# A change to a kernel

A Trainium2 kernel in raw Bass. Each change is traced through the code before it is run; then its result is given, and at the end why.

## The inputs

From the reference program:

~~~python
D_MODEL = 1024
BATCH = 1
SEQ = 1024
DEPTH = 2
DEC_BATCH = 8
DEC_SEQ = 4
PAST_LEN = 8192
PAGE_SIZE = 128
N_EVEN = (DEPTH + 1) // 2
N_ODD = DEPTH // 2
MLA_HEADS = 8
MLA_NOPE = 64
MLA_ROPE = 32
MLA_V = 64
MLA_Q_LORA = 384
MLA_KV_LORA = 256
MLA_WIDTH = MLA_HEADS * MLA_V
MLA_SCALE = (MLA_NOPE + MLA_ROPE) ** -0.5
ROPE_THETA = 10000.0
S5_GROUPS = 32
S5_GROUP_CH = 16
S5_STATE = 64
S5_WIDTH = S5_GROUPS * S5_GROUP_CH
NSA_HEADS = 16
NSA_KV_GROUPS = 2
NSA_REP = NSA_HEADS // NSA_KV_GROUPS
NSA_HEAD_DIM = 64
NSA_WIDTH = NSA_HEADS * NSA_HEAD_DIM
NSA_KV_WIDTH = NSA_KV_GROUPS * NSA_HEAD_DIM
NSA_BLOCK = 64
NSA_TOPK = 16
NSA_WINDOW = 512
NSA_QCHUNK = 64
NSA_SCALE = NSA_HEAD_DIM ** -0.5
FORCED_BONUS = float(NSA_REP + 1)
Q_BLOCK = 128
EPS = 1e-6
EVEN_SIZES = (MLA_Q_LORA, MLA_KV_LORA, MLA_ROPE, MLA_WIDTH, S5_WIDTH, S5_WIDTH)
EVEN_IN = sum(EVEN_SIZES)
ODD_SIZES = (NSA_WIDTH,) + (NSA_KV_WIDTH,) * 6 + (3 * NSA_HEADS, NSA_WIDTH)
ODD_IN = sum(ODD_SIZES)
~~~

The reference program's inputs, by name, type and shape:

~~~text
x_prompt: float32 [1, 1024, 1024]
x_sample: float32 [8, 4, 1024]
cache_mla: float32 [1, 640, 128, 288]
state_s5: float32 [1, 8, 32, 64, 2]
cache_nsa_kv: float32 [1, 640, 128, 4, 2, 64]
state_nsa_win: float32 [1, 8, 512, 2, 2, 64]
page_table: int32 [8, 64]
norm_even: float32 [1, 1024]
w_in_even: float32 [1, 1024, 2208]
mla_g_q: float32 [1, 384]
mla_g_kv: float32 [1, 256]
mla_w_uq: float32 [1, 384, 8, 96]
mla_w_uk: float32 [1, 256, 8, 64]
mla_w_uv: float32 [1, 256, 8, 64]
s5_lambda_re: float32 [1, 32, 64]
s5_lambda_im: float32 [1, 32, 64]
s5_log_dt: float32 [1, 32]
s5_b_re: float32 [1, 32, 64, 16]
s5_b_im: float32 [1, 32, 64, 16]
s5_c_re: float32 [1, 32, 16, 64]
s5_c_im: float32 [1, 32, 16, 64]
s5_d: float32 [1, 32, 16]
s5_w_glu: float32 [1, 512, 512]
s5_b_glu: float32 [1, 512]
w_out_even: float32 [1, 1024, 1024]
norm_odd: float32 [1, 1024]
w_in_odd: float32 [1, 1024, 2864]
nsa_pe_k: float32 [1, 64, 64]
nsa_pe_v: float32 [1, 64, 64]
nsa_phi1_k: float32 [1, 4096, 64]
nsa_phi2_k: float32 [1, 64, 64]
nsa_phi1_v: float32 [1, 4096, 64]
nsa_phi2_v: float32 [1, 64, 64]
w_out_odd: float32 [1, 1024, 1024]
norm_final: float32 [1024]
~~~

## The kernel

This version passes the check below. Parts that the changes do not touch are left out, as marked.

~~~python
from contextlib import ExitStack
import numpy as np
import concourse.bass as bass
import concourse.mybir as mybir
F32 = mybir.dt.float32
I32 = mybir.dt.int32
ALU = mybir.AluOpType
ACT = mybir.ActivationFunctionType
AX = mybir.AxisListType.X
ds = bass.ds
P = 128
D_MODEL, SEQ, DB, DT = 1024, 1024, 8, 4
NS = DB * DT
NTOK = SEQ + NS
NTILE = SEQ // P
KD = D_MODEL // P
PAST, PAGE = 8192, 128
NPAGE = PAST // PAGE
# ... lines 19 to 21 left out
MH, NOPE, ROPE, MV = 8, 64, 32, 64
QL, KVL = 384, 256
ROW = KVL + ROPE
QD = NOPE + ROPE
# ... lines 26 to 37 left out
KVW = NG * HD
# ... lines 39 to 45 left out
        self.engine, self.sem, self.n = engine, sem, 0
# ... lines 47 to 62 left out
        block = ctx.enter_context(nc.Block())
        @block.sync
        def _(sp):
            sp.dma_start(c["ident"][:], a["c_ident"]).then_inc(s_load, 16)
            sp.dma_start(c["causal"][:], a["c_causal"]).then_inc(s_load, 16)
            sp.dma_start(c["winlow"][:], a["c_winlow"]).then_inc(s_load, 16)
            sp.dma_start(c["pages"][:], a["page_table"].rearrange("b p -> (b p)").unsqueeze(0)).then_inc(s_load, 16)
            sp.wait_ge(s_load, 64)
class TilePrep:
    def __init__(self, nc, c, S, x, h, hT, st, g):
        self.nc, self.c, self.S, self.x, self.h, self.hT, self.st, self.g = nc, c, S, x, h, hT, st, g
# ... lines 74 to 76 left out
        nc, S, st = self.nc, self.S, self.st
# ... lines 78 to 82 left out
        nc, S, st = self.nc, self.S, self.st
# ... lines 84 to 90 left out
        nc, S = self.nc, self.S
        pe.wait_ge(S["rs"], 2)
        for k in range(KD):
            t = nc.tensor.transpose(self.c["bank"][:, k // 4, (k % 4) * n:(k % 4 + 1) * n], self.h[:n, k * P:(k + 1) * P], self.c["ident"][:n, :n])
        t.then_inc(S["T"], 1)
    def turned(self, dve, n):
        nc, S = self.nc, self.S
        dve.wait_ge(S["T"], 1)
        for b in range(2):
            nc.vector.tensor_tensor(self.hT[:, 4 * b:4 * b + 4, :n], self.c["bank"][:, b, :4 * n].rearrange("p (k t) -> p k t", k=4),
                                    self.g[:, 4 * b:4 * b + 4].unsqueeze(2).broadcast_to((P, 4, n)), ALU.mult).then_inc(S["hT"], 1)
    def alone(self, n, src):
        nc, S = self.nc, self.S
        with nc.Block() as block:
            @block.sync
            def _(sp):
                self.load(sp, n, src)
            @block.scalar
            def _(act):
                self.squares(act, n)
            @block.tensor
            def _(pe):
                self.turn(pe, n)
            @block.vector
            def _(dve):
                self.norm(dve, n)
                self.turned(dve, n)
        next_iteration(nc, S.values())
def even_projection(nc, a, d, c, act_t):
    zaT, zbT, cqT, ckvT, krT = (act_t[k] for k in ("zaT", "zbT", "cqT", "ckvT", "krT"))
    bank = c["bank"]
# ... lines 122 to 124 left out
    tiles = [(i, P, i * P) for i in range(NTILE)] + [(NTILE, NS, SEQ)]
    groups = [tiles[3 * x:3 * x + 3] for x in range(3)]
    widths = [sum(n for _, n, _ in tl) for tl in groups]
    with ExitStack() as ctx:
        ctx.callback(nc.all_engine_barrier)
        def sb(name, shape):
            return ctx.enter_context(nc.sbuf_tensor(name, shape, F32))
# ... lines 132 to 150 left out
        S = {n: cleared(nc, ctx, "ev_s_" + n) for n in ["ss", "ms", "sd", "h", "tok", "lowc", "ss2", "ms2", "sd2", "cqn", "rows", "us", "dv"]}
# ... lines 152 to 155 left out
        order = []
# ... lines 157 to 172 left out
        with nc.Block() as block:
# ... lines 174 to 241 left out
            def _(pe):
                ident = c["ident"]
# ... lines 244 to 271 left out
                    nc.tensor.transpose(bank[:QD, f, 3 * n:4 * n], rows[:n, i % NL, ROW - QD:ROW], ident[:n, :n]).then_inc(ST["tr"], 1)
# ... lines 273 to 361 left out
                    V.tensor_copy(krT[NOPE:QD, tok0:tok0 + n], bank[NOPE:QD, f, 3 * n:4 * n]).then_inc(ST["evD"], 1)
                    f = turns.full(dve, ST, ("kv", i))
                    V.tensor_copy(ckvT[:, :, tok0:tok0 + n], bank[:, f, :2 * n].rearrange("p (k t) -> p k t", k=2)).then_inc(ST["evD"], 1)
# ... lines 365 to 371 left out
                    V.tensor_copy(uS[:, e, :, :np_ // CH], bank[:, f, :np_].rearrange("p (k j) -> p j k", j=CH)).then_inc(SF["evD"], 1)
# ... lines 373 to 397 left out
def attention(nc, c, block, S, buf, units, qT, kdim):
    bank = c["bank"]
# ... lines 400 to 428 left out
                t = nc.tensor.transpose(pT_ps[:, b * P:(b + 1) * P], p[:, u % 2, b * P:(b + 1) * P], c["ident"][:])
# ... lines 430 to 451 left out
    def _(act):
        for u in range(n):
            act.wait_ge(S["mx"], u + 1)
            if u >= 2:
                act.wait_ge(S["tr"], u - 1)
                act.wait_ge(S["rd"], u - 1)
            nc.scalar.activation(p[:, u % 2, :width(u)], scores_ps(u)[:, :width(u)], ACT.Exp, bias=nmax[:, u % 2:u % 2 + 1],
                                 accum_out=den[:, u % 2:u % 2 + 1]).then_inc(S["exp"], 1)
            if ("act", u) in side:
                side["act", u](act)
    @block.vector
    def _(dve):
        link = Chain(dve, S["dv"])
        def maximum(u):
# ... lines 466 to 468 left out
            nc.vector.tensor_reduce(nmax[:, u % 2:u % 2 + 1], scores_ps(u)[:, :width(u)], AX, ALU.max, negate=True).then_inc(S["mx"], 1)
        def turned(u):
            dve.wait_ge(S["exp"], u + 1)
# ... lines 472 to 475 left out
            if u >= 2:
                dve.wait_ge(S["pv"], u - 1)
            nc.vector.tensor_copy(pT[:, u % 2, :width(u)], pT_ps[:, :width(u)]).then_inc(S["pT"], 1)
        def out(u):
            dve.wait_ge(S["pv"], u + 1)
# ... lines 481 to 495 left out
def mla_prompt(nc, a, d, c, act_t):
    cqT, ckvT, krT, oa, qlat, qrope = (act_t[k] for k in ("cqT", "ckvT", "krT", "oa", "qlat", "qrope"))
    bank = c["bank"]
    with ExitStack() as ctx:
        ctx.callback(nc.all_engine_barrier)
        def sb(name, shape):
            return ctx.enter_context(nc.sbuf_tensor(name, shape, F32))
# ... lines 503 to 513 left out
        S = {n: cleared(nc, ctx, "mp_s_" + n) for n in ["tab", "w", "pre", "ev"] + ATT_SEMS}
        half = ROPE // 2
        with nc.Block() as block:
            @block.sync
            def _(sp):
                sp.dma_start(cosT[NOPE:QD], a["c_rope_cosT"]).then_inc(S["tab"], 16)
                sp.dma_start(sinT[NOPE:QD], a["c_rope_sinT"]).then_inc(S["tab"], 16)
                sp.wait_ge(S["tab"], 32)
        with nc.Fori(0, MH) as h:
            with nc.Block() as block:
                @block.sync
                def _(sp):
                    uq = a["mla_w_uq"][0].rearrange("(k p) h e -> p k h e", p=P)
                    sp.dma_start(wq[:, :, 0:QD], uq[:, :, ds(h, 1), :].rearrange("p k h e -> p k (h e)")).then_inc(S["w"], 16)
                    for lo, src in ((QD, NOPE + half), (QD + half, NOPE)):
                        sp.dma_start(wq[:, :, lo:lo + half], uq[:, :, ds(h, 1), src:src + half].rearrange("p k h e -> p k (h e)")).then_inc(S["w"], 16)
                    for dst, src in ((wk, a["mla_w_uk"]), (wv, a["mla_w_uv"])):
                        sp.dma_start(dst[:], src[0].rearrange("(k p) h e -> p k h e", p=P)[:, :, ds(h, 1), :].rearrange("p k h e -> p k (h e)")).then_inc(S["w"], 16)
# ... lines 532 to 544 left out
                        t = nc.tensor.transpose(bank[:NOPE, 7, k * P:(k + 1) * P], wk[:, k, :], c["ident"][:])
# ... lines 546 to 555 left out
                def dve_before(dve, link):
                    for j, (t0, n) in enumerate(parts):
# ... lines 558 to 563 left out
                        nc.vector.tensor_tensor(qT[NOPE:QD, t0:t0 + n], rt[NOPE:QD, 0, :n], rt[NOPE:QD, 1, :n], ALU.add).then_inc(S["ev"], 1)
# ... lines 565 to 567 left out
                    nc.vector.tensor_copy(wkT[:].rearrange("p k e -> p (k e)"), bank[:NOPE, 7, 0:2 * P]).then_inc(S["ev"], 1)
                    for j in range(2):
                        dve.wait_ge(S["pre"], 5 + j)
                        nc.vector.tensor_copy(krT[:NOPE, j * 512:(j + 1) * 512], bank[:NOPE, 2 * j, :]).then_inc(S["qk"], 1)
                    dve.wait_ge(S["pre"], 7)
                    link(nc.vector.tensor_copy(qlat[:, :, ds(h, 1), :].rearrange("p k h t -> p k (h t)"), bank[:, 4, 0:2 * NS].rearrange("p (k t) -> p k t", k=2)))
                    nc.vector.tensor_copy(qrope[NOPE:QD, ds(h, 1), :].rearrange("p h t -> p (h t)"), qT[NOPE:QD, SEQ:NTOK]).then_inc(S["qk"], 1)
# ... lines 575 to 583 left out
class Ring:
    def __init__(self, order, size=4, base=0):
        self.size, self.base = size, base
        self.names = [name for name, _ in order]
        self.place = {name: n for n, name in enumerate(self.names)}
        counts = {"D": 0, "A": 0}
        self.emptied = []
        for _, by in order:
            counts[by] += 1
            self.emptied.append((by, counts[by]))
        self.at = 0
    def fill(self, pe, S, name):
        n = self.place[name]
        assert n == self.at
        self.at += 1
        if n >= self.size:
            by, count = self.emptied[n - self.size]
            pe.wait_ge(S["ev" + by], count)
        return self.base + n % self.size
    def full(self, eng, S, name):
        n = self.place[name]
        eng.wait_ge(S["tr"], n + 1)
        return self.base + n % self.size
    def wait_emptied(self, eng, S, name):
        by, count = self.emptied[self.place[name]]
        eng.wait_ge(S["ev" + by], count)
def mla_sample(nc, a, d, c, act_t):
    ckvT, krT, oa, qlat, qrope = (act_t[k] for k in ("ckvT", "krT", "oa", "qlat", "qrope"))
    bank = c["bank"]
    NQ = MH * DT
    GP = 4
    NSG = NPAGE // (4 * GP)
    NN = DB * NSG
    AHEAD = 2
    with ExitStack() as ctx:
        ctx.callback(nc.all_engine_barrier)
        def sb(name, shape):
# ... lines 621 to 632 stand in the diff
        pnT = sb("ms_pnT", [DT, NQ])
# ... lines 634 to 640 stand in the diff
        nM = sb("ms_nM", [P, 1])
        one = sb("ms_one", [1, 1])
        w = sb("ms_w2", [P, NSG])
        wd = sb("ms_wd", [P, NSG])
        oc = sb("ms_oc", [P, KVL + 1])
        rd = sb("ms_rd", [NQ, 1])
        ol = sb("ms_ol", [NQ, KVL])
        olT = sb("ms_olT", [P, 2, MH, DB, DT])
        sel = sb("ms_sel", [P, NQ])
# ... lines 650 to 656 stand in the diff
        def has(b):
            return 0 <= b < DB
        def inside(m):
            return 0 <= m < NN
        steps = range(-2, NN + 4)
# ... lines 662 to 668 stand in the diff
                pair_fills(2 * m + 2)
            if h == 0 and has(b - 1):
                order.append((("nM", b - 1), "D"))
            if inside(m - 1):
                order.append((("pT", m - 1), "A"))
            if h == 1 and has(b):
                order.append((("pn", b), "D"))
            if inside(m + 1):
                pair_fills(2 * m + 3)
            if h == 3 and has(b + 1):
                order.append((("new", b + 1), "D"))
            if h == 3 and has(b):
                order.append((("row", b), "D"))
# ... lines 682 to 686 left out
        ring = Ring(order)
# ... lines 688 to 690 left out
        def fetch(eng, m, g, pages):
            for j, page in enumerate(pages):
                eng.dma_start(pg[:, 4 * GP * (m % NSG) + GP * g + j, :], a["cache_mla"][0, ds(page, 1)].rearrange("a p r -> (a p) r")).then_inc(s_group[4 * (m % NSG) + g], 16)
# ... lines 694 to 696 left out
        with nc.Block() as block:
            @block.sync
            def _(sp):
                def new_rows(b):
                    if b >= 2:
                        sp.wait_ge(S["pv"], NSG * (b - 2) + 1)
                    sp.dma_start(new[:, b % 2, :], a["o_mla_rows_sample"][0, b]).then_inc(S[f"new{b % 2}"], 16)
                for m in range(NN):
                    b, h = divmod(m, NSG)
                    pages = numbers(SP, b * NPAGE + 3 * GP * h, 3 * GP)
                    if m >= NSG:
                        sp.wait_ge(S["pv"], m - NSG + 1)
# ... lines 709 to 719 left out
            def _(pe):
                def turn(r):
                    m, half = divmod(r, 2)
                    for g in range(2):
                        slot = 4 * (m % NSG) + 2 * half + g
                        pe.wait_ge(s_group[slot], 16 * GP * (m // NSG + 1))
                        for k in range(2):
                            f = ring.fill(pe, S, (f"k{k}", r, g))
# ... lines 728 to 753 stand in the diff
                    f = ring.fill(pe, S, ("new", b))
                    o = bank[:NQ, f, 0:DT]
                    for k in range(2):
                        nc.tensor.matmul(o, q[:, b % 2, k, :], ckvT[:, k, SEQ + b * DT:SEQ + (b + 1) * DT], start=k == 0, stop=False)
                    nc.tensor.matmul(o, qr[:QD, b % 2, :], knew[:QD, b % 2, :], start=False, stop=True).then_inc(S["tr"], 1)
                def new_turn(b):
                    pe.wait_ge(S["en"], b + 1)
                    f = ring.fill(pe, S, ("pn", b))
                    nc.tensor.transpose(bank[:DT, f, 0:NQ], sn[:], c["ident"][:NQ, :NQ]).then_inc(S["tr"], 1)
                def probs(m):
                    pe.wait_ge(S["exp"], m + 1)
                    f = ring.fill(pe, S, ("pT", m))
                    for j in range(GP):
                        t = nc.tensor.transpose(bank[:, f, j * P:(j + 1) * P], p[:, m % 2, j * P:(j + 1) * P], c["ident"][:])
                    t.then_inc(S["tr"], 1)
                def values(m):
                    b, h = divmod(m, NSG)
                    ring.wait_emptied(pe, S, ("pT", m))
                    if h == 0:
                        if b >= 1:
                            pe.wait_ge(S["oc"], b)
# ... lines 775 to 781 left out
                    t.then_inc(S["pv"], 1)
                def tail_row(b):
                    pe.wait_ge(S["cm"], b + 1)
                    f = ring.fill(pe, S, ("row", b))
                    nc.tensor.transpose(bank[:1, f, 0:P], cm[:], c["ident"][:]).then_inc(S["tr"], 1)
                def tail_spread(b):
                    pe.wait_ge(S["wx"], b + 1)
                    f = ring.fill(pe, S, ("nM", b))
                    nc.tensor.matmul(bank[:, f, 0:1], row4[:].rearrange("p j r -> p (j r)"), one[:], start=True, stop=True).then_inc(S["tr"], 1)
                def tail_sum(b):
                    pe.wait_ge(S["oc"], b + 1)
                    f = ring.fill(pe, S, ("osum", b))
                    nc.tensor.matmul(bank[:NQ, f, 0:KVL + 1], sel[:], oc[:], start=True, stop=True).then_inc(S["tr"], 1)
# ... lines 795 to 798 left out
                        t = nc.tensor.transpose(bank[:, f, k * NQ:(k + 1) * NQ], ol[:, k * P:(k + 1) * P], c["ident"][:NQ, :NQ])
# ... lines 800 to 824 left out
                        tail_turn(b - 1)
                pe.wait_ge(s_v, 32)
                ring.wait_emptied(pe, S, ("olT", DB - 1))
                f = ring.fill(pe, S, "oa")
                for h in range(MH):
                    for k in range(2):
# ... lines 831 to 836 stand in the diff
                def late(m):
                    nonlocal pages
                    b, h = divmod(m, NSG)
                    if h == 0:
                        pages = numbers(AC, b * NPAGE + 3 * GP * NSG, GP * NSG)
                    if m >= NSG:
                        act.wait_ge(S["pv"], m - NSG + 1)
                    fetch(act, m, 3, pages[GP * h:GP * (h + 1)])
                def latents(r):
                    for g in range(2):
                        f = ring.full(act, S, ("k1", r, g))
# ... lines 848 to 856 stand in the diff
                    if m >= 2:
# ... lines 858 to 864 stand in the diff
                        act.wait_ge(S["pv"], m - 1)
                    nc.scalar.activation(pT[:, m % 2, :], bank[:, f, :], ACT.Copy).then_inc(S["evA"], 1)
                def weights(b):
                    ring.wait_emptied(act, S, ("nM", b))
                    nc.scalar.activation(w[:], nm[:, b % 2, :], ACT.Exp, bias=nM[:], scale=-1.0).then_inc(S["ww"], 1)
                for m in range(AHEAD):
                    late(m)
                for m in steps:
                    b, h = divmod(m, NSG)
# ... lines 874 to 886 left out
            def _(dve):
                link = Chain(dve, S["dv"])
                V = nc.vector
                def latents(r):
                    for g in range(2):
                        f = ring.full(dve, S, ("k0", r, g))
# ... lines 893 to 905 stand in the diff
                    V.tensor_tensor(sn[:], bank[:NQ, f, 0:DT], mask[:], ALU.add).then_inc(S["evD"], 1)
                    ring.wait_emptied(dve, S, ("new", b))
                    link(V.tensor_reduce(nmn[:], sn[:], AX, ALU.max, negate=True))
                def new_turned(b):
                    f = ring.full(dve, S, ("pn", b))
                    V.tensor_copy(pnT[:], bank[:DT, f, 0:NQ]).then_inc(S["evD"], 1)
                def maximum(m):
                    b, h = divmod(m, NSG)
                    dve.wait_ge(S["sc"], m + 1)
                    t = V.tensor_reduce(nm[:, b % 2, h:h + 1], bank[:, 4 + m % 2, :], AX, ALU.max, negate=True)
                    if h == 0:
                        link(t)
                        t = V.tensor_tensor(nm[:NQ, b % 2, 0:1], nm[:NQ, b % 2, 0:1], nmn[:], ALU.min)
                    t.then_inc(S["mx"], 1)
                    if h == NSG - 1:
                        dve.wait_ge(S["mx"], m + 1)
                        V.tensor_reduce(cm[:], nm[:, b % 2, :], AX, ALU.min).then_inc(S["cm"], 1)
                def tail_row(b):
                    f = ring.full(dve, S, ("row", b))
                    V.tensor_reduce(row[:], bank[:1, f, 0:P].rearrange("p (j r) -> p r j", j=4), AX, ALU.min).then_inc(S["evD"], 1)
                    ring.wait_emptied(dve, S, ("row", b))
                    V.tensor_copy(row4[:], row[:].unsqueeze(1).broadcast_to((1, 4, NQ))).then_inc(S["wx"], 1)
                def tail_spread(b):
                    f = ring.full(dve, S, ("nM", b))
                    V.tensor_copy(nM[:], bank[:, f, 0:1]).then_inc(S["evD"], 1)
                def tail_weigh(b):
                    dve.wait_ge(S["ww"], b + 1)
                    dve.wait_ge(S["en"], b + 1)
# ... lines 934 to 940 stand in the diff
                    for h in range(1, NSG):
                        t = V.scalar_tensor_tensor(out=oc[:, 0:KVL], in0=o_ps(h), scalar=w[:, h:h + 1], in1=oc[:, 0:KVL], op0=ALU.mult, op1=ALU.add)
                        if h < NSG - 1:
                            link(t)
                    t.then_inc(S["oc"], 1)
                def tail_scale(b):
                    f = ring.full(dve, S, ("osum", b))
                    link(V.reciprocal(rd[:], bank[:NQ, f, KVL:KVL + 1]))
                    V.tensor_scalar(ol[:], bank[:NQ, f, 0:KVL], rd[:], None, ALU.mult).then_inc(S["evD"], 1)
                def tail_turned(b):
                    f = ring.full(dve, S, ("olT", b))
                    for k in range(2):
                        t = V.tensor_copy(olT[:, k, :, b, :], bank[:, f, k * NQ:(k + 1) * NQ].rearrange("p (h t) -> p h t", h=MH))
                    t.then_inc(S["evD"], 1)
# ... lines 955 to 961 stand in the diff
                    if h == 2 and has(b + 1):
                        queries(b + 1)
                    if inside(m + 1):
                        latents(2 * m + 2)
                    if h == 0 and has(b - 1):
# ... lines 967 to 984 left out
                V.tensor_copy(oa[:NS, NTILE, :], bank[:NS, f, :]).then_inc(S["evD"], 1)
                ring.wait_emptied(dve, S, "oa")
def s5_matrices(nc, a, d, c, m):
    bank = c["bank"]
    with ExitStack() as ctx:
        ctx.callback(nc.all_engine_barrier)
        def sb(name, shape):
            return ctx.enter_context(nc.sbuf_tensor(name, shape, F32))
# ... lines 993 to 1027 left out
        with nc.Block() as block:
# ... lines 1029 to 1047 left out
            def _(pool):
                nc.gpsimd.memset(toep[:], 0.0).then_inc(s_zero, 1)
            @block.scalar
            def _(act):
                act.wait_ge(s_lam, 16 * 6)
                nc.scalar.activation(w[:, 0], ldt[:], ACT.Exp).then_inc(s_act, 1)
                act.wait_ge(s_arg, 1)
                nc.scalar.activation(w[:, 2], w[:, 1], ACT.Exp).then_inc(s_act, 1)
                act.wait_ge(s_arg, 2)
                nc.scalar.activation(m["rot"][:, 1], w[:, 4], ACT.Sin).then_inc(s_act, 1)
                nc.scalar.activation(w[:, 5], w[:, 4], ACT.Sin, scale=0.5).then_inc(s_act, 1)
                load_c(act, 1, "s5_c_im")
# ... lines 1060 to 1064 left out
                        t = nc.tensor.transpose(bank[:, 0, (2 * i + hf) * P:(2 * i + hf + 1) * P], c_in[:, i, hf, :], c["ident"][:])
# ... lines 1066 to 1069 left out
                        t = nc.tensor.transpose(bank[:, 4 * i + k // 4, (k % 4) * P:(k % 4 + 1) * P], xb[:, i, k].rearrange("p j q -> p (j q)"), c["ident"][:])
# ... lines 1071 to 1161 left out
def s5_prompt(nc, a, d, c, m, hlast):
    bank = c["bank"]
    HK = NPAIR // 2
    HG = SG // 2
    out, binT, toep = m["out"], m["binT"], m["toep"]
    with ExitStack() as ctx:
        ctx.callback(nc.all_engine_barrier)
        def sb(name, shape):
            return ctx.enter_context(nc.sbuf_tensor(name, shape, F32))
# ... lines 1171 to 1180 left out
        S = {n: cleared(nc, ctx, "sp_s_" + n) for n in names}
        for hf in range(2):
            k0 = HK * hf
            with nc.Block() as block:
                @block.sync
                def _(sp):
                    for j in range(CH):
                        sp.dma_start(u[SC * j:SC * (j + 1)], d["u"].rearrange("(g q) j k -> q g j k", q=SC)[:, HG * hf:HG * (hf + 1), j, :]).then_inc(S["u"], 16)
                    for q4 in range(4):
                        sp.wait_ge(S["g"], q4 + 1)
                        for i in range(CH):
                            sp.dma_start(d["y"].rearrange("(k r p) i c -> p r k i c", p=SC, r=2)[:, q4 // 2, k0 + 4 * (q4 % 2):k0 + 4 * (q4 % 2) + 4, i, :],
                                         y[SC * i:SC * (i + 1), 4 * q4:4 * q4 + 4, :]).then_inc(S["st"], 16)
                    sp.wait_ge(S["st"], 16 * CH * 4)
# ... lines 1195 to 1217 left out
                def _(act):
                    for q4 in range(4):
                        act.wait_ge(S["y"], q4 + 1)
                        nc.scalar.activation(y[:, 4 * q4:4 * q4 + 4, :].rearrange("p g k -> p (g k)"), bank[:, 4 + q4, :], ACT.Gelu_apprx_tanh).then_inc(S["g"], 1)
# ... lines 1222 to 1267 left out
    bank = c["bank"]
# ... lines 1269 to 1272 left out
        def sb(name, shape):
            return ctx.enter_context(nc.sbuf_tensor(name, shape, F32))
# ... lines 1275 to 1283 left out
        S = {n: cleared(nc, ctx, "ss_s_" + n) for n in names}
        with nc.Block() as block:
            @block.sync
            def _(sp):
                for t4 in range(DT):
                    sp.dma_start(u[LO + SC * t4:LO + SC * (t4 + 1)], d["us"].rearrange("(g q) t b -> q g t b", q=SC)[:, :, t4, :]).then_inc(S["ld"], 16)
                sp.dma_start(st_in[:], a["state_s5"][0].rearrange("b (k r) n c -> (b k) (r n) c", r=2)).then_inc(S["ld"], 16)
                sp.wait_ge(S["g"], 2)
                for t4 in range(DT):
                    sp.dma_start(d["ys"].rearrange("(g p) t b -> p g t b", p=SC)[:, :, t4, :], y[LO + SC * t4:LO + SC * (t4 + 1)]).then_inc(S["st"], 16)
                sp.wait_ge(S["so"], 2)
                sp.dma_start(a["o_s5_state_sample"][0].rearrange("b (k r) n c -> (b k) (r n) c", r=2), st_s[:]).then_inc(S["st"], 16)
                sp.dma_start(a["o_s5_state_prompt"][0, 0].rearrange("(k r) n c -> k (r n) c", r=2), st_p[:]).then_inc(S["st"], 16)
                sp.wait_ge(S["st"], 16 * (DT + 2))
# ... lines 1298 to 1301 left out
                    x = nc.tensor.transpose(bank[:, 0, i * P:(i + 1) * P], st_in[:, :, i], c["ident"][:])
# ... lines 1303 to 1316 left out
                    nc.tensor.transpose(bank[:, 4, i * P:(i + 1) * P], hl[:, i].rearrange("p b k -> p (b k)"), c["ident"][:])
                    x = nc.tensor.transpose(bank[:NPAIR, 5, i * P:(i + 1) * P], hlast[:, i, :], c["ident"][:])
                x.then_inc(S["stt"], 1)
            @block.scalar
            def _(act):
                act.wait_ge(S["y"], 1)
                for r in range(2):
                    nc.scalar.activation(y[LO:P].rearrange("p (k r) b -> p r k b", r=2)[:, r], bank[LO:P, 6 + r, 0:NPAIR * DB].rearrange("p (k b) -> p k b", b=DB),
                                         ACT.Gelu_apprx_tanh).then_inc(S["g"], 1)
# ... lines 1326 to 1347 left out
    bank = c["bank"]
    with ExitStack() as ctx:
        ctx.callback(nc.all_engine_barrier)
        def sb(name, shape):
            return ctx.enter_context(nc.sbuf_tensor(name, shape, F32))
# ... lines 1353 to 1364 left out
        S = {n: cleared(nc, ctx, "eo_s_" + n) for n in names}
        with nc.Block() as block:
            @block.sync
            def _(sp):
                sp.dma_start(wg[:], a["s5_w_glu"][0].rearrange("(k p) n -> p k n", p=P)).then_inc(s_wg, 16)
                sp.dma_start(bg[:], a["s5_b_glu"][0].rearrange("(k p) -> p k", p=P), allow_slow_non_contiguous=True).then_inc(s_wg, 16)
                for k in range(KD):
                    sp.dma_start(wo[:, k], a["w_out_even"][0, k * P:(k + 1) * P, :]).then_inc(s_wo, 16)
# ... lines 1373 to 1375 left out
                def _(sp):
                    sp.wait_ge(s_wg, 32)
                    if j < 2:
                        for i in range(CH):
                            src = d["y"].rearrange("(e p) i k -> p e i k", p=P)[:, :, i, j * 64:(j + 1) * 64]
                            sp.dma_start(gT[:, :, i * 64:(i + 1) * 64], src).then_inc(S["g"], 16)
                    else:
                        sp.dma_start(gT[:, :, 0:NS], d["ys"].rearrange("(e p) t b -> p e (t b)", p=P)).then_inc(S["g"], 16)
                @block.tensor
                def _(pe):
                    pe.wait_ge(S["g"], 16 * (CH if j < 2 else 1))
                    pe.wait_ge(s_wg, 32)
                    for e in range(4):
                        for k in range(4):
                            t = nc.tensor.matmul(bank[:, e, :n], wg[:, k, e * P:(e + 1) * P], gT[:, k, :n], start=k == 0, stop=k == 3)
                        t.then_inc(S["mm"], 1)
                @block.scalar
                def _(act):
                    for e in range(4):
                        act.wait_ge(S["mm"], e + 1)
                        if e >= 2:
                            act.wait_ge(S["dv"], 2 * (e - 1))
                        nc.scalar.activation(sg[:, e % 2, :n], bank[:, e, :n], ACT.Sigmoid, bias=bg[:, e:e + 1]).then_inc(S["sg"], 1)
# ... lines 1399 to 1411 left out
        def iteration(after=None, now=None, before=None):
            with nc.Block() as block:
                @block.sync
                def _(sp):
                    if now:
                        sp.dma_start(x[:now[0]], now[3]).then_inc(S["x"], 16)
                    if before:
                        sp.dma_start(d["x1"][ds(before[1], before[0]), :], x1[:before[0]]).then_inc(S["st"], 16)
                        sp.wait_ge(S["st"], 16)
# ... lines 1421 to 1434 left out
                                t = nc.tensor.transpose(bank[:, 0, k * n:(k + 1) * n], sg[:n, 0, k * P:(k + 1) * P], c["ident"][:n, :n])
                            t.then_inc(S["T"], 1)
                @block.scalar
                def _(act):
                    if after:
                        n, tok0, i = after[:3]
                        nc.scalar.activation(sg[:n, 0, :], oa[:n, ds(i, 1), :].rearrange("p i e -> p (i e)"), ACT.Copy).then_inc(S["T"], 1)
                        if now:
                            act.wait_ge(S["o"], 2)
                        nc.scalar.activation(mixb[:, :, :n], zbT[:, :, ds(tok0, n)], ACT.Copy).then_inc(S["mix"], 1)
# ... lines 1445 to 1463 left out
        iteration(after=prompt(0))
        iteration(after=prompt(1), now=prompt(0))
        with nc.Fori(1, NTILE - 1) as i:
            iteration(after=(P, (i + 1) * P, i + 1), now=prompt(i), before=(P, (i - 1) * P, i - 1))
        iteration(after=sample, now=prompt(NTILE - 1), before=prompt(NTILE - 2))
        iteration(now=sample, before=prompt(NTILE - 1))
        iteration(before=sample)
def odd_projection(nc, a, d, c, o):
    kv, ksT, kwT, gate, kTs = (o[k] for k in ("kv", "ksT", "kwT", "gate", "kTs"))
    bank = c["bank"]
# ... lines 1474 to 1476 left out
    tiles = [(i, P, i * P) for i in range(NTILE)] + [(NTILE, NS, SEQ)]
    groups = [tiles[3 * x:3 * x + 3] for x in range(3)]
    widths = [sum(n for _, n, _ in tl) for tl in groups]
    with ExitStack() as ctx:
        ctx.callback(nc.all_engine_barrier)
        def sb(name, shape):
            return ctx.enter_context(nc.sbuf_tensor(name, shape, F32))
# ... lines 1484 to 1497 left out
        S = {n: cleared(nc, ctx, "op_s_" + n) for n in ["ss", "ms", "sd", "h", "dv"]}
# ... lines 1499 to 1501 left out
        order = []
# ... lines 1503 to 1518 left out
        with nc.Block() as block:
# ... lines 1520 to 1602 left out
            def _(pe):
                ident = c["ident"]
# ... lines 1605 to 1681 left out
                    V.tensor_copy(kv_rows(i, 0, 512), bank[:n, f, :]).then_inc(SK["evD"], 1)
# ... lines 1683 to 1687 left out
                        V.tensor_copy(kwT[:HD, :, tok0:tok0 + n], bank[:HD, f, 2 * n:4 * n].rearrange("p (g t) -> p g t", g=2)).then_inc(ST["evD"], 1)
                    else:
                        V.tensor_copy(kTs[:].rearrange("p j t -> p (j t)"), bank[:, f, 0:2 * n]).then_inc(ST["evD"], 1)
# ... lines 1691 to 1695 left out
                    V.tensor_scalar(qS[:, e % NQS, :widths[x3]], bank[:, f, :widths[x3]], NSA_SCALE, None, ALU.mult).then_inc(SF["evD"], 1)
# ... lines 1697 to 1715 left out
def compress(nc, a, d, c, o):
    kv, kcT, vc, kcp, vcp = (o[k] for k in ("kv", "kcT", "vc", "kcp", "vcp"))
    bank = c["bank"]
    HP = NPAGE // 2
    QP = HP // 2
    NC = 2 * NTILE
    NN = 2 * DB
    NBUF = 3
    with ExitStack() as ctx:
        ctx.callback(nc.all_engine_barrier)
        def sb(name, shape):
            return ctx.enter_context(nc.sbuf_tensor(name, shape, F32))
# ... lines 1728 to 1730 left out
        bias = sb("cm_bias", [P, 1])
        pg = sb("cm_pg", [P, NBUF, HP, 2 * KVW])
# ... lines 1733 to 1736 left out
        S = {n: cleared(nc, ctx, "cm_s_" + n) for n in names}
# ... lines 1738 to 1761 left out
            def _(sp):
                load_weights(sp, 0)
                for n in range(NN):
                    load_half(sp, SP, 0, n)
# ... lines 1766 to 1838 left out
def nsa_prompt(nc, a, d, c, o):
    kv, ksT, kwT, gate, kcp, vcp, oall = (o[k] for k in ("kv", "ksT", "kwT", "gate", "kcp", "vcp", "oall"))
    bank = c["bank"]
    NC = 2 * NTILE
    KQ = HD + 1
    NPS, NST, NPT = 4, 8, 3
    QUAD = 4
    W32 = 32
    with ExitStack() as ctx:
        ctx.callback(nc.all_engine_barrier)
        def sb(name, shape):
            return ctx.enter_context(nc.sbuf_tensor(name, shape, F32))
        qT = sb("np_q", [P, NH, SEQ])
        cmask = sb("np_cmask", [P, NTILE, NC])
        sc = sb("np_sc", [P, QUAD, NTILE, W32])
        cm = sb("np_cm", [P, 3, QUAD, NTILE])
# ... lines 1855 to 1865 left out
        S = {n: cleared(nc, ctx, "np_s_" + n) for n in ["sc", "mx", "exp", "tr", "evA", "evD", "pv", "rd", "o", "cx", "ce", "cp", "dv"]}
# ... lines 1867 to 1877 left out
        per = 2 * NTILE
        at, holder, place, issued = 0, [None] * 4, [], [[] for _ in range(n)]
# ... lines 1880 to 1910 left out
        order = []
# ... lines 1912 to 1926 left out
        ring = Ring(order, 2, 4)
        with nc.Block() as block:
# ... lines 1929 to 1941 left out
            def _(pe):
# ... lines 1943 to 1960 left out
                        t = nc.tensor.transpose(bank[:, f, (b - lo) * P:(b - lo + 1) * P], p[:, u % NPS, b * P:(b + 1) * P], c["ident"][:])
                    t.then_inc(S["tr"], 1)
                def weighted(u, ci):
# ... lines 1964 to 1968 left out
                    slot = (first[u] + ci) % NPT
# ... lines 1970 to 1992 left out
                                t = nc.tensor.transpose(bank[:, f, m * P:(m + 1) * P], sc[:, x, 4 * j:4 * j + 4, :].rearrange("p i n -> p (i n)"), c["ident"][:])
# ... lines 1994 to 2020 left out
            def _(act):
                act.dma_start(qT[HD:KQ], a["c_slope"].unsqueeze(0)).then_inc(s_tab, 16)
                def exponent(u):
# ... lines 2024 to 2028 left out
                    nc.scalar.activation(p[:, u % NPS, :width(u)], scores_ps(u)[:, :width(u)], ACT.Exp, bias=nmax[:, u % NST:u % NST + 1],
                                         accum_out=den[:, u % NST:u % NST + 1]).then_inc(S["exp"], 1)
# ... lines 2031 to 2080 left out
                    V.tensor_reduce(nmax[:, u % NST:u % NST + 1], ps[:, :width(u)], AX, ALU.max, negate=True).then_inc(S["mx"], 1)
# ... lines 2082 to 2129 left out
def nsa_sample(nc, a, d, c, o):
# ... lines 2131 to 2134 left out
    GP = 4
    NU = NPAGE // (2 * GP)
    NN = DB * NU
# ... lines 2138 to 2141 left out
    with ExitStack() as ctx:
        ctx.callback(nc.all_engine_barrier)
        def sb(name, shape):
            return ctx.enter_context(nc.sbuf_tensor(name, shape, F32))
        qall = sb("ns_qall", [P, NR, NS])
        q = sb("ns_q", [P, 2, 2, NQ])
        pg = sb("ns_pg", [P, NPAGE, 2 * KVW])
        kT = sb("ns_kT", [P, 2, 2, 512])
# ... lines 2150 to 2152 left out
        sn = sb("ns_sn", [NQ, 2, 2, DT])
# ... lines 2154 to 2174 left out
        nm = sb("ns_nm", [P, 2, NU])
        nmn = sb("ns_nmn", [NQ, 2])
        gd = sb("ns_gd", [P, 2, NU])
        gdn = sb("ns_gdn", [NQ, 2])
        cm = sb("ns_cm", [P, 1])
# ... lines 2180 to 2185 left out
        oc = sb("ns_oc", [P, HD + 1])
# ... lines 2187 to 2241 left out
        with nc.Block() as block:
# ... lines 2243 to 2262 left out
            def _(pool):
                nc.gpsimd.memset(q[:, 1], 0.0).then_inc(s_zero, 1)
                pool.wait_ge(s_w, 16 * 17)
                for n in range(NN):
                    b, u = divmod(n, NU)
                    pool.wait_ge(S["sel"], b + 1)
                    if b >= 1:
                        pool.wait_ge(S["s"], n - NU + 1)
                    nc.gpsimd.tensor_tensor(comb[:, u, :].rearrange("p (m k) -> p m k", k=BLK), kalibi[:].unsqueeze(1).broadcast_to((P, 8, BLK)),
                                            selp[:, b % 2, u, :].unsqueeze(2).broadcast_to((P, 8, BLK)), ALU.add).then_inc(S["cb"], 1)
# ... lines 2273 to 2361 left out
            def _(pe):
                ident = c["ident"]
# ... lines 2364 to 2642 left out
        def sb(name, shape):
            return ctx.enter_context(nc.sbuf_tensor(name, shape, F32))
# ... lines 2645 to 2660 left out
            def _(sp):
                for k in range(KD):
                    sp.dma_start(wo[:, k], a["w_out_odd"][0, k * P:(k + 1) * P, :]).then_inc(s_w, 16)
                sp.dma_start(gf[:], a["norm_final"].partition_broadcast(P)).then_inc(s_w, 16)
                for b in range(DB):
                    for k in range(3):
                        sp.dma_start(os[DT * b:DT * (b + 1), k], d["os"][b, :, k, :].rearrange("(h t) x -> t h x", t=DT)).then_inc(s_os, 16)
                sp.wait_ge(s_w, 16 * (KD + 1))
                sp.wait_ge(s_os, 16 * 3 * DB)
# ... lines 2670 to 2714 left out
                def _(sp):
                    if now:
                        main_load(sp, now[0], now[1])
                    if after:
                        prep_load(sp, after[0], after[1])
                    if before:
                        final_store(sp, before[0], before[1](sp))
                @block.tensor
                def _(pe):
                    if now:
                        main_products(pe, now[0])
                    if after:
                        prep_turn(pe, after[0])
                @block.scalar
                def _(act):
                    if before:
                        final_squares(act, before[0])
                @block.vector
                def _(dve):
                    link = Chain(dve, S["dv"])
                    if after:
                        prep_gate(dve, after[0], after[2](dve, link))
                    if before:
                        final_norm(dve, link, before[0])
                        dve.wait_ge(S["y"], 1)
                    if now:
                        main_add(dve, now[0])
                    if after:
                        if now:
                            dve.wait_ge(S["mm"], 2)
                        prep_turned(dve, after[0])
# ... lines 2746 to 2765 left out
def build(nc, a):
# ... lines 2767 to 2776 left out
    with ExitStack() as ctx:
        def sb(name, shape, dt=F32):
            return ctx.enter_context(nc.sbuf_tensor(name, shape, dt))
# ... lines 2780 to 2783 left out
        with ExitStack() as even:
# ... lines 2785 to 2788 left out
            with nc.sbuf_tensor("cqT", [P, 3, NTOK], F32, side="right") as act_t["cqT"]:
# ... lines 2790 to 2883 left out
~~~

## The check

Each version is built for the chip and then run in the instruction-level simulator with its race detector on. The run must end, and the outputs must be finite and agree with the reference within bounds. A version can fail by a data race, a semaphore race, a deadlock, NaN or inf, wrong values, a read of memory that it has not written, or a refusal by the build. The simulator fills memory that was never written with NaN and refuses most reads of bytes that still belong to an earlier tile.

## Change 1, to the kernel above

~~~diff
--- before.py
+++ after.py
@@ -621,12 +621,14 @@
             return ctx.enter_context(nc.sbuf_tensor(name, shape, F32))
         pg = sb("ms_pg", [P, NPAGE, ROW])
         kT = sb("ms_kT", [P, 3, 2, 2, 512])
-        rT = sb("ms_rT", [P, 3, 2, 512])
+        pk = sb("ms_pk", [P, 2, 4, GP * ROPE])
+        rT = sb("ms_rT", [P, 2, 512])
         p = sb("ms_p", [P, 2, 512])
         pT = sb("ms_pT", [P, 2, 512])
         mask = sb("ms_mask", [NQ, DT])
         q = sb("ms_q", [P, 2, 2, NQ])
         qr = sb("ms_qr", [P, 2, NQ])
+        qr4 = sb("ms_qr4", [P, 2, GP, NQ])
         knew = sb("ms_knew", [P, 2, DT])
         new = sb("ms_new", [DT, 2, ROW])
         sn = sb("ms_sn", [NQ, DT])
@@ -634,7 +636,7 @@
         nm = sb("ms_nm", [P, 2, NSG])
         nmn = sb("ms_nmn", [NQ, 1])
         gd = sb("ms_gd", [P, 2, NSG])
-        gdn = sb("ms_gdn", [NQ, 1])
+        gdn = sb("ms_gdn", [NQ, 2])
         cm = sb("ms_cm", [P, 1])
         row = sb("ms_row", [1, NQ])
         row4 = sb("ms_row4", [1, 4, NQ])
@@ -650,7 +652,7 @@
         wv = sb("ms_wv", [P, 2, MW])
         s_w = cleared(nc, ctx, "ms_s_w")
         s_v = cleared(nc, ctx, "ms_s_v")
-        names = ["new0", "new1", "q", "tr", "evD", "evA", "sc", "mx", "exp", "en", "pv", "dv", "cm", "wx", "ww", "oc", "zero", "fin"]
+        names = ["new0", "new1", "q", "tr", "evD", "evA", "sc", "mx", "exp", "en", "pv", "dv", "cm", "wx", "ww", "oc", "zero", "fin", "pk"]
         S = {n: cleared(nc, ctx, "ms_s_" + n) for n in names}
         s_group = [cleared(nc, ctx, f"ms_s_group{i}") for i in range(4 * NSG)]
         SP, AC = mybir.EngineType.SP, mybir.EngineType.Activation
@@ -662,7 +664,9 @@
         order = []
         def pair_fills(r):
             for g in range(2):
-                order.extend([(("k0", r, g), "D"), (("k1", r, g), "A"), (("r", r, g), "AD"[g])])
+                order.extend([(("k0", r, g), "D"), (("k1", r, g), "A")])
+            if r % 2:
+                order.append((("r", r // 2), "D"))
         for m in steps:
             b, h = divmod(m, NSG)
             if inside(m + 1):
@@ -728,26 +732,29 @@
                             for j in range(GP):
                                 t = nc.tensor.transpose(bank[:, f, j * P:(j + 1) * P], pg[:, GP * slot + j, k * P:(k + 1) * P], c["ident"][:])
                             t.then_inc(S["tr"], 1)
-                        f = ring.fill(pe, S, ("r", r, g))
-                        for j in range(GP):
-                            t = nc.tensor.transpose(bank[:QD, f, j * P:(j + 1) * P], pg[:, GP * slot + j, ROW - QD:ROW], c["ident"][:])
+                    if half:
+                        pe.wait_ge(S["pk"], 4 * (m + 1))
+                        f = ring.fill(pe, S, ("r", m))
+                        for g in range(4):
+                            t = nc.tensor.transpose(bank[:, f, g * P:(g + 1) * P], pk[:, m % 2, g, :], c["ident"][:])
                         t.then_inc(S["tr"], 1)
                 def score(m):
                     b = m // NSG
                     for r in (2 * m, 2 * m + 1):
                         for g in range(2):
-                            for part in ("k0", "k1", "r"):
+                            for part in ("k0", "k1"):
                                 ring.wait_emptied(pe, S, (part, r, g))
+                    ring.wait_emptied(pe, S, ("r", m))
                     if m >= 2:
                         pe.wait_ge(S["exp"], m - 1)
-                    for k in range(3):
+                    for k in range(2):
                         for x in range(4):
                             r, g = 2 * m + x // 2, x % 2
-                            o = bank[x * NQ:(x + 1) * NQ, 4 + m % 2, :]
-                            if k < 2:
-                                t = nc.tensor.matmul(o, q[:, b % 2, k, :], kT[:, r % 3, g, k, :], start=k == 0, stop=False)
-                            else:
-                                t = nc.tensor.matmul(o, qr[:QD, b % 2, :], rT[:QD, r % 3, g, :], start=False, stop=True)
+                            nc.tensor.matmul(bank[x * NQ:(x + 1) * NQ, 4 + m % 2, :], q[:, b % 2, k, :], kT[:, r % 3, g, k, :], start=k == 0, stop=False)
+                    for j in range(GP):
+                        for x in range(4):
+                            o = bank[x * NQ:(x + 1) * NQ, 4 + m % 2, j * P:(j + 1) * P]
+                            t = nc.tensor.matmul(o, qr4[:, b % 2, j, :], rT[:, m % 2, x * P:(x + 1) * P], start=False, stop=j == GP - 1)
                     t.then_inc(S["sc"], 1)
                 def new_scores(b):
                     pe.wait_ge(S["q"], b + 1)
@@ -831,6 +838,15 @@
                         t = nc.tensor.matmul(bank[:NS, f, h * MV:(h + 1) * MV], olT[:, k, h].rearrange("p b t -> p (b t)"), wv[:, k, h * MV:(h + 1) * MV],
                                              start=k == 0, stop=k == 1)
                 t.then_inc(S["tr"], 1)
+            @block.gpsimd
+            def _(pool):
+                for m in range(NN):
+                    for g in range(4):
+                        slot = 4 * (m % NSG) + g
+                        pool.wait_ge(s_group[slot], 16 * GP * (m // NSG + 1))
+                        if m >= 2:
+                            pool.wait_ge(S["tr"], ring.place["r", m - 2] + 1)
+                        nc.gpsimd.tensor_copy(pk[:, m % 2, g, :].rearrange("p (j r) -> p j r", r=ROPE), pg[:, GP * slot:GP * (slot + 1), KVL:ROW]).then_inc(S["pk"], 1)
             @block.scalar
             def _(act):
                 pages = None
@@ -848,9 +864,6 @@
                         if r >= 3:
                             act.wait_ge(S["sc"], (r - 3) // 2 + 1)
                         nc.scalar.activation(kT[:, r % 3, g, 1, :], bank[:, f, :], ACT.Copy).then_inc(S["evA"], 1)
-                        if g == 0:
-                            f = ring.full(act, S, ("r", r, g))
-                            nc.scalar.activation(rT[:QD, r % 3, 0, :], bank[:QD, f, :], ACT.Copy).then_inc(S["evA"], 1)
                 def exponent(m):
                     b, h = divmod(m, NSG)
                     act.wait_ge(S["mx"], m + 1)
@@ -858,7 +871,7 @@
                         act.wait_ge(S["tr"], ring.place["pT", m - 2] + 1)
                     nc.scalar.activation(p[:, m % 2, :], bank[:, 4 + m % 2, :], ACT.Exp, bias=nm[:, b % 2, h:h + 1], accum_out=gd[:, b % 2, h:h + 1]).then_inc(S["exp"], 1)
                     if h == 0:
-                        nc.scalar.activation(sn[:], sn[:], ACT.Exp, bias=nm[:NQ, b % 2, 0:1], accum_out=gdn[:]).then_inc(S["en"], 1)
+                        nc.scalar.activation(sn[:], sn[:], ACT.Exp, bias=nm[:NQ, b % 2, 0:1], accum_out=gdn[:, b % 2:b % 2 + 1]).then_inc(S["en"], 1)
                 def probs(m):
                     f = ring.full(act, S, ("pT", m))
                     if m >= 2:
@@ -893,13 +906,18 @@
                         if r >= 3:
                             dve.wait_ge(S["sc"], (r - 3) // 2 + 1)
                         V.tensor_copy(kT[:, r % 3, g, 0, :], bank[:, f, :]).then_inc(S["evD"], 1)
-                        if g:
-                            f = ring.full(dve, S, ("r", r, g))
-                            V.tensor_copy(rT[:QD, r % 3, 1, :], bank[:QD, f, :]).then_inc(S["evD"], 1)
+                    if r % 2:
+                        m = r // 2
+                        f = ring.full(dve, S, ("r", m))
+                        if m >= 2:
+                            dve.wait_ge(S["sc"], m - 1)
+                        V.tensor_copy(rT[:, m % 2, :], bank[:, f, :]).then_inc(S["evD"], 1)
                 def queries(b):
                     for k in range(2):
                         V.tensor_copy(q[:, b % 2, k, :].rearrange("p (h t) -> p h t", t=DT), qlat[:, k, :, b * DT:(b + 1) * DT])
                     V.tensor_copy(knew[NOPE:QD, b % 2, :], krT[NOPE:QD, SEQ + b * DT:SEQ + (b + 1) * DT])
+                    for j in range(4):
+                        V.tensor_copy(qr4[ROPE * j:ROPE * (j + 1), b % 2, j, :].rearrange("p (h t) -> p h t", t=DT), qrope[NOPE:QD, :, b * DT:(b + 1) * DT])
                     V.tensor_copy(qr[NOPE:QD, b % 2, :].rearrange("p (h t) -> p h t", t=DT), qrope[NOPE:QD, :, b * DT:(b + 1) * DT]).then_inc(S["q"], 1)
                 def new_maximum(b):
                     f = ring.full(dve, S, ("new", b))
@@ -934,7 +952,7 @@
                     dve.wait_ge(S["exp"], NSG * (b + 1))
                     dve.wait_ge(S["pv"], NSG * (b + 1))
                     g4 = gd[:, b % 2, :]
-                    link(V.tensor_tensor(gd[:NQ, b % 2, 0:1], gd[:NQ, b % 2, 0:1], gdn[:], ALU.add))
+                    link(V.tensor_tensor(gd[:NQ, b % 2, 0:1], gd[:NQ, b % 2, 0:1], gdn[:, b % 2:b % 2 + 1], ALU.add))
                     link(V.tensor_tensor(wd[:], w[:], g4, ALU.mult))
                     link(V.tensor_reduce(oc[:, KVL:KVL + 1], wd[:], AX, ALU.add))
                     link(V.tensor_scalar(oc[:, 0:KVL], o_ps(0), w[:, 0:1], None, ALU.mult))
@@ -955,7 +973,8 @@
                 V.memset(qr[:NOPE], 0.0).then_inc(S["zero"], 1)
                 V.memset(knew[:NOPE], 0.0).then_inc(S["zero"], 1)
                 V.memset(one[:], 1.0).then_inc(S["zero"], 1)
-                dve.wait_ge(S["zero"], 3)
+                V.memset(qr4[:], 0.0).then_inc(S["zero"], 1)
+                dve.wait_ge(S["zero"], 4)
                 dve.wait_ge(s_w, 32)
                 for m in steps:
                     b, h = divmod(m, NSG)
~~~

### Trace

1. The hunks, in order.
- Buffers: `rT` shrinks to `[P, 2, 512]`; `pk` `[P, 2, 4, 128]` and `qr4` `[P, 2, 4, 32]` are new.
- `gdn` goes from one column to two.
- A semaphore `pk` is added.
- Ring order: the per-group `r` fills go, and one fill `("r", m)`, emptied by "D", follows odd `r`.
- PE `turn`: four full transposes of `pk` when `half` is 1. PE `score`: two latent passes, then 16 matmuls over 128-column pieces.
- A GpSimd program packs rope columns from `pg` to `pk`.
- ACT: the `r` evacuation is removed, and `accum_out` takes a `gdn` column.
- DVE: an `rT` copy per m, `qr4` copies in `queries`, the `gdn` column read, a memset of `qr4`, and the wait on `zero` raised to 4.

2. Space. Per partition the old `rT` is 3·2·512·4 = 12288 B. The new `rT` is 4096, `pk` 4096, `qr4` 1024, and `gdn` adds 4. The total falls by 3068 B. Closed.

3. Does the fill order match the ring? `Ring.fill` asserts `n == self.at`. For r = 0, `pair_fills` gives k0/k1 of g = 0, then of g = 1. For r = 1 it gives the same four and then `("r", 0)`. PE `turn(1)` loops g and k, calling `ring.fill(pe, S, (f"k{k}", r, g))`, and after the loop, `if half:`, calls `ring.fill(pe, S, ("r", m))` with m = 0. These agree. For the last, r = 2·31+1 = 63, both name `("r", 31)`. The increment `t.then_inc(S["tr"], 1)` sits in the `if half` body, one per fill.

4. Are the emptying counts right? "D" entries per odd r are k0 g0, k0 g1, r. DVE `latents` copies k0 for g = 0, then g = 1, then `("r", m)`, each with one `evD`. ACT has k1 twice, each with one `evA`; its removed `r` copy left the "A" list as well. Closed by the order list.

5. Shape and content of the pack. For m = 5, h = 1, slots are 4..7. The GpSimd source `pg[:, GP * slot:GP * (slot + 1), KVL:ROW]` is [128, 4, 32], and the destination is viewed as `p j r` with r = 32. Both operands are fp32 in SBUF, so GpSimd's ban on PSUM does not arise. The transpose of `pk[:, 1, g, :]` puts row 32j + r, column token, at `bank[:, f, g*128:...]`: 512 fp32, one bank.
In `score`, piece (j, x) multiplies `qr4[:, b % 2, j, :]`, nonzero only on rows 32j..32j+31, by `rT[:, m % 2, x * P:(x + 1) * P]`. That yields page j of group x, at output columns 128j. The latent part uses r = 2m + x//2, g = x%2, whose slot is 4h + x and whose columns also run by page j. The same keys meet.

6. Accumulation. Each x writes partitions 32x..32x+31, its own quadrant. `start=k == 0` covers all 512 columns, clearing and setting bits for that bank and quadrant. The other quadrants' starts do not clear it: the Trainium skill's PSUM page limits the zero region to the bank times the quadrants written. The 128-column pieces have `start=False`, so each adds where bits are set.
Pieces j = 0..2 are never marked `stop`. Does that leave them wrong? The same page says `last_mm` has no observable effect, so the sums stand. Whether the builder minds the flag is not shown; the last piece in each quadrant does carry it.

7. Is `pk` ordered both ways? First trips: m = 0, 1 write halves 0 and 1 with no wait, and PE waits `pk` ≥ 4 and ≥ 8. At m = 2 the pool waits `tr` ≥ place("r", 0)+1, the increment of the last transpose reading half 0. At m = 31 it waits for `("r", 29)`, and PE waits 128 = 4·32. Can the count 4(m+1) be met by later packs while an earlier one is open? The GpSimd page says instruction completion needs all eight cores, and all increments come from one queue; the page does warn that cores may drift between consecutive instructions. Here no pack reads what another wrote: each core reads its own partitions of DMA data. The four packs of m also write disjoint g. A drift therefore exposes no stale read within the pool, and the FIFO queue with completion-attached increments supports the count.

8. Is `pg` protected from the new reader? For m = 4 the pool waits `s_group[slot]` ≥ 16·4·2 = 128, the full count of both rounds. Refill of these slots for m = 8 waits `pv` ≥ 5, that is `values(4)`. PE reaches that after `turn(9)` in its queue, which waited `pk` ≥ 20, so the pool has finished reading m = 4. The late group on ACT has the same wait. Closed by `pe.wait_ge(S["pk"], 4 * (m + 1))`.

9. Deadlock through the pool? Pack m needs the four groups of m and `tr` from m-2. PE's `turn(2m+1)` already waited for groups 2 and 3, and `turn(2m)` for 0 and 1. So the pool adds no fetch that PE did not need. The `tr` it wants precedes that turn on PE. DVE's new wait `sc` ≥ m-1 is for score m-2; the k0 copy just above it, with r = 2m+1, already waits (2m-2)//2+1 = m. The new wait is weaker. PE and ACT step loops are partly left out, but no stronger dependence is introduced.

10. `rT` reuse. DVE writes half m%2 after `sc` ≥ m-1, so score m-2 is finished. Score m waits `ring.wait_emptied(pe, S, ("r", m))`. Both directions close.

11. `qr4`. Memset covers all 128 partitions, and `dve.wait_ge(S["zero"], 4)` precedes `queries(0)` at step -2 (b = -1, h = 2). The copies take `qrope[64:96]` to partitions 32j, aligned starts with one SBUF input, so the two-input quadrant hang does not apply. Each has 32 partitions by 8 by 4. The increment `q` sits on the following `qr` copy in the FIFO DVE queue, and `new_scores(b)` waits for it.
Is reuse safe? `queries(b+1)` runs at m = 4b+2 and overwrites the half last read by score 4b-1. At step 4b+1, `latents(8b+4)` waited `sc` ≥ (8b+1)//2+1 = 4b+1, so score 4b is done. Closed by that line. The zero rows outside 32j remain zero, since each copy rewrites only its own rows.

12. `gdn`. ACT writes column b%2 and DVE reads the same one after `en` ≥ b+1. The next write to that column, for b+2, needs `mx` of m = 4(b+2), which DVE issues after `tail_weigh(b)` if the tail runs in the following sample's steps, as the ring's `("nM", b - 1)` at h = 0 suggests. The exact tail line is left out. With two columns the write for b+1 goes to the other column, so it does not touch the one that `tail_weigh(b)` reads.

13. Weighing. Counts, contents and hazards agree. The riskiest new access is GpSimd's read of `pg` against the refill DMA, closed by PE's `pk` wait ahead of `pv`. Residual doubt lies with the unstopped pieces and the omitted step loops. The forecast is a pass.

Verdict before the run: it passes the check (chance of passing: 82 in 100).

### Result

The version passed the check. It also gave the right result on a Trainium2 chip.

## Why change 1 passed

A near version failed with a data race:

~~~text
PsumBankConflict: PSUM bank conflict (core 0): PE WRITE(bank) and the earlier PE WRITE(bank) both use PSUM bank 4, partitions 32-63, and nothing orders them: the earlier instruction is PE instruction #1919 and engine PE is only synchronized with PE instructions through #1893. PSUM collision: two Tensor Engine matmuls from different row tiles (stationary operands at SBUF partitions 32 and 0, tiling mode 32x32) write the same PSUM bank quadrant (partitions 32-63 and 32-63) without ordering. The PE array runs different row tiles of one tiling mode concurrently; on trn2 this is NRT error 1004 (PSUM_COLLISION) at 4 or more fp32 columns per matmul and silently wrong sums at 1-2 columns.
[cut]
~~~

From that version to this one (the hunks that bear on the fault; 3 others are left out):

~~~diff
--- before.py
+++ after.py
@@ -629,5 +629,5 @@
         q = sb("ms_q", [P, 2, 2, NQ])
         qr = sb("ms_qr", [P, 2, NQ])
-        qr4 = sb("ms_qr4", [P, 2, NQ])
+        qr4 = sb("ms_qr4", [P, 2, GP, NQ])
         knew = sb("ms_knew", [P, 2, DT])
         new = sb("ms_new", [DT, 2, ROW])
@@ -752,9 +752,8 @@
                             r, g = 2 * m + x // 2, x % 2
                             nc.tensor.matmul(bank[x * NQ:(x + 1) * NQ, 4 + m % 2, :], q[:, b % 2, k, :], kT[:, r % 3, g, k, :], start=k == 0, stop=False)
-                    for s_ in range(4):
-                        for j in range(GP):
-                            x = (j + s_) % 4
+                    for j in range(GP):
+                        for x in range(4):
                             o = bank[x * NQ:(x + 1) * NQ, 4 + m % 2, j * P:(j + 1) * P]
-                            t = nc.tensor.matmul(o, qr4[ROPE * j:ROPE * (j + 1), b % 2, :], rT[ROPE * j:ROPE * (j + 1), m % 2, x * P:(x + 1) * P], start=False, stop=s_ == 3)
+                            t = nc.tensor.matmul(o, qr4[:, b % 2, j, :], rT[:, m % 2, x * P:(x + 1) * P], start=False, stop=j == GP - 1)
                     t.then_inc(S["sc"], 1)
                 def new_scores(b):
@@ -919,5 +918,5 @@
                     V.tensor_copy(knew[NOPE:QD, b % 2, :], krT[NOPE:QD, SEQ + b * DT:SEQ + (b + 1) * DT])
                     for j in range(4):
-                        V.tensor_copy(qr4[ROPE * j:ROPE * (j + 1), b % 2, :].rearrange("p (h t) -> p h t", t=DT), qrope[NOPE:QD, :, b * DT:(b + 1) * DT])
+                        V.tensor_copy(qr4[ROPE * j:ROPE * (j + 1), b % 2, j, :].rearrange("p (h t) -> p h t", t=DT), qrope[NOPE:QD, :, b * DT:(b + 1) * DT])
                     V.tensor_copy(qr[NOPE:QD, b % 2, :].rearrange("p (h t) -> p h t", t=DT), qrope[NOPE:QD, :, b * DT:(b + 1) * DT]).then_inc(S["q"], 1)
                 def new_maximum(b):
@@ -975,5 +974,6 @@
                 V.memset(knew[:NOPE], 0.0).then_inc(S["zero"], 1)
                 V.memset(one[:], 1.0).then_inc(S["zero"], 1)
-                dve.wait_ge(S["zero"], 3)
+                V.memset(qr4[:], 0.0).then_inc(S["zero"], 1)
+                dve.wait_ge(S["zero"], 4)
                 dve.wait_ge(s_w, 32)
                 for m in steps:
~~~

The place most easily broken is the rope part of `score`, where sixteen matmuls add into four quadrants of bank `4 + m % 2`. It holds because `qr4[:, b % 2, j, :]` and `rT[:, m % 2, x * P:(x + 1) * P]` span all 128 partitions. Every write then uses the whole row extent, so no two writes of a quadrant come from different row tiles. The zeros from `V.memset(qr4[:], 0.0)` cancel the other three pages, and the per-j copies fill only rows 32j to 32j+31.

The near version sliced both operands with `ROPE * j:ROPE * (j + 1)`, giving 32-row tiles at starts 0, 32, 64 and 96. Its message names bank 4, partitions 32-63, and stationary operands at 32 and 0. The likely pair is s_=0, j=1 followed by s_=1, j=0: both have x=1, at columns 128-255 and 0-127. Disjoint columns do not help.

The rule, from the message and the Trainium skill's PSUM page: different row tiles of one tiling mode must not write one bank quadrant unordered. The rotation `x = (j + s_) % 4` spread neighbouring matmuls over quadrants but ordered nothing. At 128 columns the message's error 1004 would apply; no chip run of the near version is shown.

The trace in hindsight. The forecast was right. Steps 5 and 6 came nearest the deciding point: step 5 noted that `qr4` is "nonzero only on rows 32j..32j+31", and step 6 checked quadrants and accumulate bits. Neither asked which row tiles write a quadrant, so the risk seen in the near version was left unclosed; step 13 named the `pg` refill instead.

The result settles step 6's doubt over pieces with no `stop`: the build accepts them and the sums agree, on the chip too. Step 12 rested on the tail order in left-out lines, and steps 8 and 9 partly on the left-out step loops; the simulator's pass found no fault there. No second fault was named.

To carry over. When small-contraction matmuls are packed into one PSUM bank, list for each bank quadrant the stationary operands' start partitions: different 32-row tiles of one tiling mode need ordering even at disjoint columns, while zero-padded operands spanning all 128 rows avoid the conflict.
